# A change to a kernel

A Trainium2 kernel in raw Bass. Each change is traced through the code before it is run; then its result is given, and at the end why.

## The inputs

From the reference program:

~~~python
D_MODEL = 1024
BATCH = 1
SEQ = 512
DEPTH = 1
CHUNK = 64
Q_BLOCK = 128
ROPE_THETA = 500000.0
EPS = 1e-6
NEG = -1e30
MLA_HEADS = 8
MLA_Q_LORA = 384
MLA_KV_LORA = 256
MLA_NOPE = 64
MLA_ROPE = 32
MLA_V = 64
DSA_HEADS = 8
DSA_HEAD_DIM = 64
DSA_ROT = DSA_HEAD_DIM // 4
IDX_HEADS = 8
IDX_DIM = 64
IDX_ROT = IDX_DIM // 4
DSA_TOPK_MAX = 256
N_GROUPS = 8
EXPERTS_PER_GROUP = 4
N_EXPERTS = N_GROUPS * EXPERTS_PER_GROUP
EXPERT_FF = 256
TOPK_IN_GROUP = 2
IN_SIZES = (
    MLA_Q_LORA,
    MLA_KV_LORA,
    MLA_ROPE,
    DSA_HEADS * DSA_HEAD_DIM,
    DSA_HEADS * DSA_HEAD_DIM,
    DSA_HEADS * DSA_HEAD_DIM,
    IDX_HEADS * IDX_DIM,
    IDX_DIM,
    IDX_HEADS,
    D_MODEL,
    D_MODEL,
)
IN_WIDTH = sum(IN_SIZES)
N_META = 16
CONV_WIDTH = D_MODEL
CONV_KERNEL = 31
RWKV_HEAD = 64
RWKV_HEADS = D_MODEL // RWKV_HEAD
RWKV_WIDTH = RWKV_HEADS * RWKV_HEAD
DECAY_LORA = 64
ICLR_LORA = 64
GATE_LORA = 160
D_FF = 2816
FFN_KERNEL = 3
ALPHA = (2.0 * DEPTH) ** 0.25
def setup_inputs(seed=0):
    out = dict(first_inputs(seed))
    for name, value in second_inputs(seed + 1).items():
        if name != "x":
            out[name + "_2"] = value
    return out
def setup_inputs(seed=0):
    import zlib
    import numpy as np
    out = dict(_drawn_inputs(seed))
    spreads = {}
    factors = {'mla_q_norm_g': 2.944, 'b_router_group': 2.857, 'b_router_expert': 3.609}
    for name, (base, spread) in spreads.items():
        noise = np.random.default_rng([zlib.crc32(name.encode()), seed]).standard_normal(out[name].shape)
        drawn = base * np.exp(spread * noise) if base else spread * noise
        out[name] = __import__('jax').numpy.asarray(drawn.astype(out[name].dtype))
    for name, factor in factors.items():
        out[name] = (out[name] * factor).astype(out[name].dtype)
    return out
~~~

## The kernel

This version passes the check below. Parts that the changes do not touch are left out, as marked.

~~~python
from contextlib import ExitStack
import numpy as np
import concourse.bass as bass
from concourse import mybir
F32 = mybir.dt.float32
F32R = mybir.dt.float32r
ALU = mybir.AluOpType
ACT = mybir.ActivationFunctionType
AX = mybir.AxisListType.X
P = 128
D = 1024
KD = D // P
T1 = 512
# ... lines 14 to 24 left out
N_EXP, FF = 32, 256
# ... lines 26 to 28 left out
NF = D_FF // P
ALPHA = 2.0 ** 0.25
RH = 16
CH = 64
# ... lines 33 to 207 left out
def program(nc, x_t, slabs, moe_slabs, params_d, router_bias, const0, const1, const2, out):
    top = ExitStack()
    with top:
        count = [0]
        first_sems = []
        def sem(name, first=None):
            count[0] += 1
            if first is None:
                return top.enter_context(nc.semaphore(name))
            first_sems.append(nc.alloc_semaphore(name=name))
            return first_sems[-1]
        def sbt(ctx, name, shape, dt=F32):
            return ctx.enter_context(nc.sbuf_tensor(name, shape, dt))
        def block():
            return nc.Block(no_gpsimd_drain=True)
        h_d = nc.dram_tensor("h_spill", [P, KD, T2], F32, kind="Internal").ap()
# ... lines 224 to 226 left out
        acc = [top.enter_context(nc.psum_tensor(f"acc{j}", [P, 2, 512], F32)) for j in range(4)]
# ... lines 228 to 233 left out
        def link(e, eng, ins):
            c = chains[e]
            c[1] += 1
            ins.then_inc(c[0], 1)
            eng.wait_ge(c[0], c[1])
        def k0(name, n=P, at=0):
            return c0[:, C0[name] + at:C0[name] + at + n]
# ... lines 241 to 251 left out
        def load_slabs(sp, name=None):
# ... lines 253 to 379 left out
        def normalize(tag, src, dst, kt, t, mean, gain, bias=None, eps=EPS_RMS, func=None, sent=None):
# ... lines 381 to 386 left out
            with ExitStack() as ctx:
# ... lines 388 to 390 left out
                with block() as b:
# ... lines 392 to 406 left out
                    def _(act):
# ... lines 408 to 415 left out
                        nc.scalar.activation(fold(std[:, :], t), A(1, t), ACT.Sqrt,
                                             bias=k0("eps", 1, eps)).then_inc(rooted, 1)
                        if centre:
                            for k in range(kt):
                                wait(act, scaled, k + 1)
                                ins = nc.scalar.activation(dst(k), dst(k), func or ACT.Identity, scale=gain(k),
                                                           bias=bias(k))
                                if sent:
                                    ins.then_inc(sent[0], 1)
# ... lines 425 to 451 left out
        def first_block(xt):
            with ExitStack() as c1x:
# ... lines 454 to 457 left out
                with block() as b:
                    @b.sync
                    def _(sp):
                        sp.dma_start(xt[:, :, :], x_t).then_inc(loaded, 16)
# ... lines 462 to 475 left out
        def enter_second(xt, h, c2):
# ... lines 477 to 479 left out
            with ExitStack() as ex, block() as b:
# ... lines 481 to 511 left out
                def _(act):
                    act.wait_ge(scaled, 1)
                    for k in range(KD):
                        nc.scalar.activation(h[:, k, META:T2], xt[:, k, :], ACT.Copy, scale=pcol("final_norm_g", k)).then_inc(scaled, 1)
                    for k in range(4):
                        nc.scalar.activation(sqx[k][:, :], xt[:, k, :], ACT.Square).then_inc(x_sq, 1)
                    for k in range(KD):
# ... lines 519 to 522 left out
                        if k < 4:
                            act.wait_ge(x_summed, k + 1)
                            nc.scalar.activation(sqx[k][:, :], xt[:, k + 4, :], ACT.Square).then_inc(x_sq, 1)
# ... lines 526 to 531 left out
                def _(dve):
                    tt = nc.vector.tensor_tensor
                    dve.wait_ge(meaned, 1)
                    for k in range(KD):
                        tt(fold(h[:, k, :], T2), fold(h[:, k, :], T2), A(0, T2), ALU.subtract).then_inc(centred, 1)
# ... lines 537 to 540 left out
                    tt(fold(root[:, :], T2), A(1, T2), fold(ease[:, :], T2), ALU.add).then_inc(under, 1)
# ... lines 542 to 544 left out
                    for k in range(KD):
                        tt(h[:, k, :], h[:, k, :], root[:, :], ALU.mult).then_inc(normed, 1)
        def attention_part(att, xt, h, k1):
# ... lines 548 to 551 left out
            gb = sbt(att, "gb", [P, KD, T1])
# ... lines 553 to 576 left out
            with ExitStack() as px:
# ... lines 578 to 584 left out
                with block() as b:
                    sq = lambda i: gb[:, i % 4, :]
                    std = lambda i: gb[:, 4 + i, :]
                    prod = [gb[:, 6, :], gb[:, 7, :]]
# ... lines 589 to 627 left out
                    def _(act):
                        w.begin(act, ["c_q"], hx)
                        def root(j, n):
                            act.wait_ge(c_summed, n)
                            nc.scalar.activation(std(j), acc[2 + j][:, 1, :], ACT.Sqrt, bias=k0("eps", 1, EPS_RMS)).then_inc(c_root, 1)
# ... lines 633 to 670 left out
                logit_ready, logit_out, rel_used = sem("logit_ready", True), sem("logit_out", True), sem("rel_used", True)
                g_ready, g_out = sem("gates_ready", True), sem("gates_out", True)
# ... lines 673 to 683 stand in the diff
                            for u in which:
                                qt, hd = units[u]
                                nk, r0 = (qt + 1) * P, 64 * (hd % 2)
                                if u >= 4:
# ... lines 688 to 694 stand in the diff
                    @b.scalar
                    def _(act):
                        def relus(which):
# ... lines 698 to 714 stand in the diff
                        for u, (qt, hd) in enumerate(units):
                            nk, s = (qt + 1) * P, sel[qt]
# ... lines 717 to 726 stand in the diff
                                continue
                            dve.wait_ge(rel_used, u + 1)
                            link("dve", dve, nc.vector.memset(s[0:64, nk - 64:nk], NEG))
# ... lines 730 to 795 left out
            with ExitStack() as px, block() as b:
# ... lines 797 to 809 left out
                def _(dve):
                    ax.dve(dve)
                    bx.dve(dve)
                    for i in range(16):
                        dve.wait_ge(oy_ready, i + 1)
                        d, g = (h, ga) if i < 8 else (gb, gb)
# ... lines 816 to 818 left out
                def _(pool):
                    w.all_pool(pool, ["w_o_a", "w_o_b"])
                    for i in range(8):
                        pool.wait_ge(oy_out, 9 + i)
                        link("pool", pool, nc.gpsimd.tensor_tensor(h[:, i, :], h[:, i, :], gb[:, i, :], ALU.add))
# ... lines 824 to 826 left out
        def out_projection(xt, h):
            xo_ready, xo_out = sem("xo_ready", True), sem("xo_out", True)
            with ExitStack() as px, block() as b:
# ... lines 830 to 840 left out
                def _(dve):
                    yx.dve(dve)
                    for i in range(8):
                        dve.wait_ge(xo_ready, i + 1)
                        nc.vector.tensor_tensor(xt[:, i, :], xt[:, i, :], acc[i % 4][:, 0, :],
# ... lines 846 to 853 left out
        def attend(kinds):
# ... lines 855 to 858 left out
            with ExitStack() as ax, block() as b:
# ... lines 860 to 868 left out
                def _(pe):
# ... lines 870 to 876 left out
                    def turn(p):
                        for h_ in two:
                            pe.wait_ge(scaled, 2 * p + h_ + 1)
                            if p >= 1:
                                pe.wait_ge(pt_out, 2 * p + h_ - 1)
                            for kt in range(pairs[p][1] + 1):
                                mm = nc.tensor.transpose(acc[2][:, h_, kt * P:(kt + 1) * P],
                                                         sc[p % 2][h_][:, kt * P:(kt + 1) * P], k0("ident"))
                            mm.then_inc(pt_ready, 1)
# ... lines 886 to 955 left out
        def route(h, k1, h_tok, comb, rank, passes):
# ... lines 957 to 959 left out
            with ExitStack() as rx, block() as b:
# ... lines 961 to 980 left out
                def _(pe):
# ... lines 982 to 987 left out
                    for i in range(8):
# ... lines 989 to 991 left out
                        for q in range(4):
                            mm = nc.tensor.transpose(acc[i % 4][:, 1, q * P:(q + 1) * P],
                                                     h[:, 4 * half + q, tok * P:(tok + 1) * P], k0("ident"))
# ... lines 995 to 998 left out
                            nc.tensor.matmul(acc[0][:, 0, 8 * tok:8 * tok + 8], k1("before" if t == tok else "ones"),
                                             hot[:, t, :], start=(t == 0), stop=(t == tok))
# ... lines 1001 to 1004 left out
                def _(dve):
                    v = nc.vector
                    L = lambda ins: link("dve", dve, ins)
# ... lines 1008 to 1013 left out
                    def first_best(x, top, n, rev, tmp, best, signal=None):
# ... lines 1015 to 1018 left out
                        ins = v.tensor_tensor(best, tmp, bc(9, n), ALU.is_equal)
                        if signal is None:
                            L(ins)
                        else:
                            ins.then_inc(signal, 1)
# ... lines 1024 to 1071 left out
        def experts(mx, xt, h, k1):
# ... lines 1073 to 1082 left out
            unused_found, fetched, x_turned, put_back = sem("unused_found", True), sem("rows_fetched", True), sem("rows_turned", True), sem("rows_back", True)
            g_hi, g_lo, c_copied, y_out = sem("g_hi", True), sem("g_lo", True), sem("c_copied", True), sem("y_out", True)
            silued, hid_made, hid_turned = sem("silued", True), sem("hid_made", True), sem("hid_turned", True)
            hid_hi, hid_lo, moved_on, stepped = sem("hid_hi", True), sem("hid_lo", True), sem("moved_on", True), sem("pool_stepped", True)
            y_free = sem("y_free", True)
            bank = lambda i: acc[i // 2][:, i % 2, :]
            I32 = mybir.dt.int32
            with ExitStack() as ex, block() as b:
                ringm = [sbt(ex, f"moe_ring{j}", [P, 1024]) for j in range(AHEAD)]
                whi = [sbt(ex, f"moe_whi{j}", [P, 1024], F32R) for j in range(AHEAD)]
                wlo = [sbt(ex, f"moe_wlo{j}", [P, 1024], F32R) for j in range(AHEAD)]
# ... lines 1094 to 1099 left out
                sl, hid = [[sbt(ex, f"{n}{i}", [P, FF]) for i in range(2)] for n in ("silu", "hid")]
                hidt = [[sbt(ex, f"hid_t{i}_{n}", [P, FF], F32R) for n in ("hi", "lo")] for i in range(2)]
# ... lines 1102 to 1132 left out
                def _(pe):
# ... lines 1134 to 1139 left out
                    def turn_rows(n):
                        pe.wait_ge(fetched, n * 16 + 16)
                        for k in range(KD):
                            mm = nc.tensor.transpose(bank(5 + k // 4)[:, k % 4 * P:k % 4 * P + P], rows[:, k * P:(k + 1) * P], k0("ident"))
                            if k % 4 == 3:
                                mm.then_inc(x_turned, 1)
                    def body(n, g):
# ... lines 1147 to 1149 left out
                        def gate_up(e):
                            if e >= 2:
                                pe.wait_ge(hid_made, n * 4 + e - 1)
                            for i in range(4):
# ... lines 1154 to 1157 left out
                                        mm = mmul(bank(e % 2), x[:, k * P:(k + 1) * P], w[:, q * 512:q * 512 + 512],
                                                  start=(k == 0 and m == 0), stop=(k == KD - 1 and m == 2))
                                mm.then_inc(w_used, 1)
                        def turn(e):
                            pe.wait_ge(hid_made, n * 4 + e + 1)
                            if e > 0:
                                pe.wait_ge(hid_lo, n * 4 + e)
                            for f in range(2):
                                mm = nc.tensor.transpose(bank(4)[:, f * P:(f + 1) * P], hid[e % 2][:, f * P:(f + 1) * P], k0("ident"))
                            mm.then_inc(hid_turned, 1)
                        def down(e):
                            if e == 0:
                                pe.wait_ge(y_out, n * 2 + 2)
                            pe.wait_ge(hid_lo, n * 4 + e + 1)
                            for f in range(2):
                                hi, lo = slab(number["down", e, f])
                                x_hi_, x_lo_ = hidt[e % 2]
# ... lines 1175 to 1181 left out
                        pe.wait_ge(c_copied, n + 1)
                        list_slots(n + 1, bass.ds(g + 1, 1))
# ... lines 1184 to 1194 stand in the diff
                        down(3)
                    list_slots(0, slice(0, 1))
# ... lines 1197 to 1199 left out
                def _(act):
                    cp_ = lambda d, s_: nc.scalar.activation(d, s_, ACT.Copy)
                    def slots(n):
                        for i in range(2):
                            act.wait_ge(x_turned, n * 2 + i + 1)
                            cp_(hg[0][:, 512 * i:512 * i + 512], bank(5 + i)).then_inc(g_hi, 1)
                    def weights(n):
                        act.wait_ge(listed, n + 1)
                        act.wait_ge(index_made, n + 1)
                        cp_(cs[:, :], bank(7)[:, 0:4]).then_inc(c_copied, 1)
                    def body(n, g):
# ... lines 1211 to 1213 left out
                        def silu(e):
                            act.wait_ge(w_used, n * PER + number["gate_up", e, 3] + 1)
                            if e >= 2:
                                act.wait_ge(hid_made, n * 4 + e - 1)
                            nc.scalar.activation(sl[e % 2][:, :], bank(e % 2)[:, 0:FF], ACT.Silu).then_inc(silued, 1)
                        def turn(e):
                            act.wait_ge(hid_turned, n * 4 + e + 1)
                            cp_(hidt[e % 2][0][:, :], bank(4)[:, 0:FF]).then_inc(hid_hi, 1)
                        rounds(0, 4)
                        silu(0)
                        rounds(4, 8)
                        silu(1)
# ... lines 1226 to 1237 stand in the diff
                        act.wait_ge(hid_made, n * 4 + 4)
                        weights(n + 1)
                        act.wait_ge(w_used, n * PER + PER)
                        act.wait_ge(y_free, n + 1)
                        for i in range(2):
                            cp_(ys[:, i * 512:i * 512 + 512], bank(2 + i)).then_inc(y_out, 1)
# ... lines 1244 to 1251 left out
                def _(dve):
                    tt = nc.vector.tensor_tensor
                    def make_onehot(group):
                        for t in range(4):
                            ins = nc.vector.tensor_scalar(gm[:, t, :], k1("iota"), rank[:, t, group], None, ALU.is_equal)
                        ins.then_inc(onehot, 1)
# ... lines 1258 to 1264 left out
                    def slots(n):
                        for i in range(2):
                            dve.wait_ge(g_hi, n * 2 + i + 1)
                            at = slice(512 * i, 512 * i + 512)
                            tt(hg[1][:, at], bank(5 + i), hg[0][:, at].bitcast(F32), ALU.subtract).then_inc(g_lo, 1)
                    def body(n, g):
                        def rests(lo, hi):
                            for u in range(lo, hi):
                                rest_slab(dve, tt, n, u + AHEAD)
                        def hidden(e):
# ... lines 1275 to 1279 left out
                            nc.vector.scalar_tensor_tensor(out=hid[e % 2][:, :], in0=sl[e % 2][:, :], scalar=cs[:, e:e + 1],
                                                           in1=bank(e % 2)[:, FF:2 * FF], op0=ALU.mult,
                                                           op1=ALU.mult).then_inc(hid_made, 1)
                        def turn(e):
                            dve.wait_ge(hid_hi, n * 4 + e + 1)
                            tt(hidt[e % 2][1][:, :], bank(4)[:, 0:FF], hidt[e % 2][0][:, :].bitcast(F32),
                               ALU.subtract).then_inc(hid_lo, 1)
                        rests(0, 4)
                        hidden(0)
                        dve.wait_ge(index_kept, n + 1)
                        indices(n + 1)
                        make_onehot(bass.ds(g + 2, 1))
                        rests(4, 8)
                        hidden(1)
# ... lines 1294 to 1305 stand in the diff
                    def next_pass(ps):
                        for half in range(2):
# ... lines 1308 to 1314 left out
                    for u in range(AHEAD):
                        rest_slab(dve, tt, 0, u)
# ... lines 1317 to 1340 left out
            with ExitStack() as ex, block() as b:
# ... lines 1342 to 1350 left out
                def _(pe):
                    for t in range(4):
                        pe.wait_ge(came[t], 16)
                    for k in range(KD):
                        if k >= 4:
                            pe.wait_ge(m_added, k - 3)
                        for t in range(4):
                            mm = nc.tensor.transpose(bank(k % 4)[:, t * P:(t + 1) * P], mt[t][:, k * P:(k + 1) * P], k0("ident"))
                        mm.then_inc(m_turned, 1)
                @b.vector
                def _(dve):
                    for k in range(KD):
                        dve.wait_ge(m_turned, k + 1)
                        nc.vector.tensor_tensor(xt[:, k, :], xt[:, k, :], bank(k % 4), ALU.add).then_inc(m_added, 1)
        def second_block(h, c2):
            def k2(name, n=CH, at=0):
                return c2[:, C2[name] + at:C2[name] + at + n]
            with ExitStack() as rx:
                mixers(rx, h, k2)
            ffn(h)
        def mixers(rx, h, k2):
            spilled = sem("spilled")
            wa, xg = sbt(rx, "wa", [P, T2]), sbt(rx, "xg", [P, 2, T2])
            r, k, v = (sbt(rx, n, [P, KD, T2]) for n in ("rw_r", "rw_k", "rw_v"))
            with ExitStack() as cx:
# ... lines 1376 to 1381 left out
                with ExitStack() as gx, block() as b:
                    sg = [sbt(gx, f"glu_sg{i}", [P, T2]) for i in range(2)]
# ... lines 1384 to 1417 left out
                rw_dest = ([r[:, i, :] for i in range(8)] + [k[:, i, :] for i in range(8)]
                           + [v[:, i, :] for i in range(8)] + [wa[:, :]] + [xg[:, i, :] for i in range(2)])
# ... lines 1420 to 1422 left out
                with ExitStack() as tx, block() as b:
# ... lines 1424 to 1456 left out
                    def _(dve):
# ... lines 1458 to 1460 left out
                        def conv(n):
# ... lines 1462 to 1465 left out
                            if j == 0:
                                ins = nc.vector.tensor_scalar(csum(q), x, tap(q, 0), par[:, o_b + q:o_b + q + 1], ALU.mult, ALU.add)
                            else:
                                d = fold(cv[:, q, :], T2) if j == TAPS - 1 else csum(q)
                                ins = nc.vector.scalar_tensor_tensor(out=d, in0=x, scalar=tap(q, j), in1=csum(q),
                                                                     op0=ALU.mult, op1=ALU.add)
                            ins.then_inc(tapped, 1)
# ... lines 1473 to 1492 left out
                normalize("lnconv", lambda q: cv[:, q, :], lambda q: cv[:, q, :], KD, T2, k0("mean1024"),
                          lambda q: pcol("conv_ln_g", q), lambda q: pcol("conv_ln_b", q), EPS_LN, ACT.Silu)
                ya_out, ya_done = sem("ya_out"), sem("ya_done")
                with ExitStack() as px, block() as b:
# ... lines 1497 to 1517 left out
                    def _(sp):
                        load_slabs(sp, "conv_out")
                        sp.dma_start(h_d, h[:, :, :]).then_inc(spilled, 16)
# ... lines 1521 to 1523 left out
            with ExitStack() as wx:
                a, wc = sbt(wx, "rw_a", [P, KD, T2]), sbt(wx, "rw_wc", [P, KD, 8])
                kk = h
# ... lines 1527 to 1533 stand in the diff
            sq_made, sq_used, rooted, bounded, inverted, owned = (sem("kk_" + n) for n in ("sq", "summed", "root", "bounded", "inverted", "owned"))
            spread, kk_made, scr_made, key_made, scanned = (sem("kk_" + n) for n in ("spread", "made", "scr", "key", "scanned"))
# ... lines 1536 to 1538 left out
            with ExitStack() as nx, block() as b:
# ... lines 1540 to 1547 left out
                of_heads = lambda i: k2("heads", 16, 16 * i)
# ... lines 1549 to 1605 left out
                def _(dve):
                    tt = nc.vector.tensor_tensor
# ... lines 1608 to 1613 left out
                    for i in range(8):
# ... lines 1615 to 1618 left out
                        nc.vector.tensor_tensor_scan(lw[:, i, :], k2("resets", T2), lw[:, i, :], 0.0, ALU.mult,
# ... lines 1620 to 1622 left out
                        tt(k[:, i, :], k[:, i, :], scr[:, i, :], ALU.mult).then_inc(key_made, 1)
                    for i in range(8):
# ... lines 1625 to 1628 left out
                        tt(r[:, i, :], r[:, i, :], e[:, :], ALU.mult)
# ... lines 1630 to 1636 left out
                def _(pool):
                    tt = nc.gpsimd.tensor_tensor
                    nc.gpsimd.tensor_copy(own[:, :, :], k0("ident")[0:16, 0:16].unsqueeze(2).to_broadcast([16, 16, 64])).then_inc(owned, 1)
                    for i in range(8):
                        pool.wait_ge(kk_made, i + 1)
                        pool.wait_ge(scr_made, i + 1)
                        tt(a[:, i, :], a[:, i, :], kk[:, i, :], ALU.mult).then_inc(b_made, 1)
                    for i in range(8):
                        pool.wait_ge(e_dn, i + 1)
                        pool.wait_ge(key_made, i + 1)
                        tt(k[:, i, :], k[:, i, :], ed[i % 2][:, :], ALU.mult)
                        pool.wait_ge(b_made, i + 1)
                        tt(a[:, i, :], a[:, i, :], ed[i % 2][:, :], ALU.mult).then_inc(dn_used, 1)
# ... lines 1650 to 1653 left out
        def recurrence(r, k, v, kk, a, o, wc, k2):
# ... lines 1655 to 1658 left out
            X_, M_, MT_, BACK = 0, 2, 4, 6
# ... lines 1660 to 1663 left out
            def counts():
# ... lines 1665 to 1672 left out
                def back(ti, i):
# ... lines 1674 to 1734 left out
            def did(ins, who, *key):
                sent[who] += 1
                assert plan[who][key] == sent[who], (who, key)
                ins.then_inc(sems[who], 1)
            chunk0 = lambda ti: 2 * ti
            with ExitStack() as nx, block() as b:
# ... lines 1741 to 1751 left out
                def _(pe):
# ... lines 1753 to 1866 left out
                    def back(ti, i):
# ... lines 1868 to 1874 left out
                    def tail(ti):
                        t0, n, chunks, nl = tiles[ti]
                        def turn(w, g, out_bank):
                            for q in range(4):
                                mm = nc.tensor.transpose(bank(out_bank)[0:n, q * P:(q + 1) * P],
                                                         arrays[w][:, 4 * g + q, t0:t0 + n], k0("ident"))
                            did(mm, "pe", ti, "tm", w, g)
# ... lines 1882 to 1943 left out
                    for i in range(N_PIECES):
                        back(NT - 1, i)
                @b.scalar
                def _(act):
                    cp_ = lambda d, s_: nc.scalar.activation(d, s_, ACT.Copy)
                    def front(ti):
                        for u in two:
# ... lines 1951 to 1953 left out
                            did(cp_(at[u][:, :, :], eight(bank(X_ + u))), "act", ti, "at", u)
                    def back(ti, i):
# ... lines 1956 to 1961 left out
                        did(cp_(o[:, :, t], eight(bank(BACK + 1))[:, :, 0:cn]), "act", ti, "ys", j_)
                    def tail(ti):
                        n = tiles[ti][1]
                        def turned(w, from_bank):
                            after(act, "pe", ti, "tm", w, 0)
                            did(cp_(tm[w][0:n, 0:512], bank(from_bank)[0:n, :]), "act", ti, "tm", w, 0)
                        turned(TM_V, BACK)
                        turned(TM_A, X_)
                        for u in two:
                            after(act, "pe", ti, "z", u)
                            did(cp_(z[u][:, :, :], eight(bank(M_ + u))), "act", ti, "z", u)
                        turned(TM_B, BACK)
                        turned(TM_K, X_)
                        for u in two:
                            after(act, "pe", ti, "u0", u)
                            did(cp_(uv[u][:, :, :], eight(bank(M_ + u))), "act", ti, "u0", u)
                        for c in range(len(tiles[ti][2])):
                            after(act, "pe", ti, "g", c)
                            did(cp_(gt[c][:, :, :], eight(bank(MT_ + c))), "act", ti, "g", c)
                    front(0)
                    for ti in range(NT):
                        nl = tiles[ti][3]
                        for l in range(1, nl):
                            for u in two:
                                after(act, "pe", ti, "x", u, l)
                                did(cp_(X[u][:, :, :], eight(bank(X_ + u))), "act", ti, "x", u, l)
                            if ti:
                                back(ti - 1, l - 1)
                        if ti:
                            for i in range(nl - 1, N_PIECES):
                                back(ti - 1, i)
# ... lines 1993 to 1995 left out
                    for i in range(N_PIECES):
                        back(NT - 1, i)
                @b.vector
                def _(dve):
                    tt = nc.vector.tensor_tensor
                    def front(ti):
                        for u in two:
                            after(dve, "pe", ti, "m0", u)
                            link("dve", dve, tt(M[u][:, :, :], eight(bank(M_ + u)), mask("level0_low"), ALU.mult))
                            did(tt(M[u][:, :, :], M[u][:, :, :], mask("eye"), ALU.add), "dve", ti, "m0", u)
                        for u in two:
                            after(dve, "pe", ti, "mt0", u)
                            did(tt(MT[u][:, :, :], eight(bank(MT_ + u)), mask("levels"), ALU.mult), "dve", ti, "mt0", u)
                    def back(ti, i):
                        name, j_ = piece_of(ti, i)
                        if name == "u":
# ... lines 2012 to 2014 left out
                            for u in two:
                                ins = tt(uv[u][rows, :, :], uv[u][rows, :, :], eight(bank(BACK + u)[rows, :]), ALU.add)
                            did(ins, "dve", ti, "u", j_)
                        elif name == "s" and ti < NT - 1:
# ... lines 2019 to 2021 left out
                            link("dve", dve, tt(sn[:, :, :], s[:, :, :], eight(bank(BACK)), ALU.add))
                            did(tt(sn[:, :, :], sn[:, :, :], wc[:, :, cg:cg + 1].to_broadcast([P, 8, 64]), ALU.mult),
                                "dve", ti, "s", j_)
                            after(dve, "dve", ti, "s", j_)
                        elif name == "y":
                            for c, (c0_, cn) in enumerate(tiles[ti][2]):
# ... lines 2028 to 2030 left out
                                did(tt(o[:, :, t], o[:, :, t], eight(bank(BACK + c))[:, :, 0:cn], ALU.add), "dve", ti, "y", c)
                    def tail(ti):
                        n = tiles[ti][1]
                        for u in two:
                            after(dve, "pe", ti, "aak", u)
                            did(tt(aak[u][:, :, :], eight(bank(M_ + u)), mask("strict"), ALU.mult), "dve", ti, "aak", u)
# ... lines 2037 to 2039 left out
                        for name, d, from_bank in (("ark", ark, X_), ("arb", arb, BACK)):
                            for u in two:
                                after(dve, "pe", ti, name, u)
                                did(tt(d[u][:, :, :], eight(bank(from_bank + u)), mask("incl"), ALU.mult), "dve", ti, name, u)
                    link("dve", dve, nc.vector.memset(S[0][:, :, :], 0.0))
                    front(0)
                    for ti in range(NT):
                        nl = tiles[ti][3]
                        for l in range(1, nl):
                            if ti:
                                back(ti - 1, l - 1)
                            for u in two:
# ... lines 2052 to 2054 left out
                                if l < nl - 1:
                                    tt(M[u][:, :, :], M[u][:, :, :], eight(bank(M_ + u)), ALU.add)
                                did(tt(MT[u][:, :, :], MT[u][:, :, :], eight(bank(MT_ + u)), ALU.add), "dve", ti, "m", u, l)
                        if ti:
                            for i in range(nl - 1, N_PIECES):
                                back(ti - 1, i)
# ... lines 2061 to 2063 left out
                    for i in range(N_PIECES):
                        back(NT - 1, i)
                @b.gpsimd
                def _(pool):
                    tt = nc.gpsimd.tensor_tensor
                    def off_diagonal(ti, u, l):
                        did(tt(OT[l % 2][u][:, :, :], at[u][:, :, :], mask("levels", l), ALU.mult), "pool", ti, "ot", u, l)
                    for ti in range(NT):
# ... lines 2072 to 2074 left out
                        for u in two:
                            after(pool, "dve", ti, "mt0", u)
                            did(tt(MT[u][:, :, :], MT[u][:, :, :], mask("eye"), ALU.add), "pool", ti, "mti", u)
                        for l in range(2, tiles[ti][3]):
                            for u in two:
                                if l > 2:
# ... lines 2081 to 2087 stand in the diff
            added, g_ready, gated, sig = (sem("gn_" + n) for n in ("added", "g_ready", "gated", "sig"))
            with ExitStack() as nx, block() as b:
                view = lambda i: xt[:, 2 * i:2 * i + 2, :].rearrange("p a t -> p (a t)")[:, 0:T2]
                sq, prod = [view(0), view(1)], [view(2), view(3)]
                root = sbt(nx, "gn_root", [16, T2])
                of_heads = lambda i: k2("heads", 16, 16 * i)
# ... lines 2094 to 2097 left out
                def _(pe):
# ... lines 2099 to 2105 left out
                    for i in range(8):
                        if i >= 2:
                            pe.wait_ge(centred, i - 1)
                        over(i % 2, k0("mean64"), o[:, i, :]).then_inc(meaned, 1)
# ... lines 2110 to 2112 left out
                        over(3, k0("ones64"), prod[i % 2]).then_inc(bonus, 1)
# ... lines 2114 to 2124 left out
                    def gate(i):
                        if i >= 2:
                            pe.wait_ge(gated, i - 1)
                        for q in range(2):
                            mm = over(2 + i % 2, ring[(n + q) % RING][:, i * P:(i + 1) * P], xg[:, q, :], P, q == 0, q == 1)
# ... lines 2130 to 2139 left out
                def _(act):
                    nc.scalar.activation(xg[:, :, :], xg[:, :, :], ACT.Sigmoid).then_inc(sig, 1)
# ... lines 2142 to 2147 left out
                    nc.scalar.activation(fold(root[:, :], T2), A(2, T2, 16), ACT.Sqrt,
                                         bias=k0("eps", 1, EPS_GN)[0:16, :]).then_inc(rooted, 1)
# ... lines 2150 to 2154 left out
                def _(dve):
                    tt = nc.vector.tensor_tensor
# ... lines 2157 to 2159 left out
                    def gate(i):
                        dve.wait_ge(added, i + 1)
                        dve.wait_ge(g_ready, i + 1)
                        tt(fold(o[:, i, :], T2), fold(o[:, i, :], T2), A(2 + i % 2, T2), ALU.mult).then_inc(gated, 1)
                    product(0)
                    for i in range(8):
                        dve.wait_ge(meaned, i + 1)
                        tt(fold(o[:, i, :], T2), fold(o[:, i, :], T2), A(i % 2, T2), ALU.subtract).then_inc(centred, 1)
# ... lines 2168 to 2172 left out
                        tt(fold(v[:, i, :], T2), fold(v[:, i, :], T2), A(3, T2), ALU.mult).then_inc(bonus_read, 1)
                    dve.wait_ge(rooted, 1)
                    nc.vector.reciprocal(root[:, :], root[:, :]).then_inc(inverted, 1)
                    for i in range(8):
                        dve.wait_ge(spread, i + 1)
                        tt(fold(o[:, i, :], T2), fold(o[:, i, :], T2), A(i % 2, T2), ALU.mult).then_inc(scaled, 1)
# ... lines 2179 to 2183 left out
                def _(pool):
                    nc.gpsimd.tensor_copy(own[:, :, :], k0("ident")[0:16, 0:16].unsqueeze(2).to_broadcast([16, 16, 64])).then_inc(owned, 1)
                    for i in range(8):
                        pool.wait_ge(shifted, i + 1)
                        nc.gpsimd.tensor_tensor(o[:, i, :], o[:, i, :], v[:, i, :], ALU.add).then_inc(added, 1)
# ... lines 2189 to 2195 stand in the diff
            with ExitStack() as px, block() as b:
                hx = Operand(px, "mg", KD, T2)
                w = Weights(px, "mg")
# ... lines 2199 to 2215 stand in the diff
                        nc.scalar.activation(fold(gb[:, i, :], T2), A(i % 4, T2), ACT.Sigmoid,
                                             bias=pcol("b_gate", 8 + i)).then_inc(g_out, 1)
# ... lines 2218 to 2224 left out
            with ExitStack() as px, block() as b:
# ... lines 2226 to 2236 left out
                def _(dve):
                    ox.dve(dve)
                    for i in range(8):
                        dve.wait_ge(o_ready, i + 1)
                        nc.vector.tensor_tensor(fold(gb[:, i, :], T2), fold(gb[:, i, :], T2), A(i % 4, T2),
                                                ALU.mult).then_inc(o_out, 1)
                @b.gpsimd
                def _(pool):
# ... lines 2245 to 2247 left out
                    for i in range(8):
# ... lines 2249 to 2251 left out
                        nc.gpsimd.tensor_tensor(y[:, i, :], y[:, i, :], gb[:, i, :], ALU.add).then_inc(y_done, 1)
# ... lines 2253 to 2282 left out
            normalize("ln1", ht, ht, KD, T2, k0("mean1024"), lambda q: pcol("ln1_g", q), lambda q: pcol("ln1_b", q), EPS_LN)
        def ffn(h):
            up_ready, up_read, tapped, silued, hid_made = (sem("ff_" + n) for n in ("up_ready", "up_read", "tapped", "silued", "hid"))
            dn_ready, dn_out, stored = sem("ff_dn_ready"), sem("ff_dn_out"), sem("out_stored")
            with ExitStack() as fx:
                hid = sbt(fx, "ff_hid", [P, NF, T2])
                with ExitStack() as ux, block() as b:
# ... lines 2290 to 2334 left out
                    def _(pool):
# ... lines 2336 to 2338 left out
                        for f in range(NF):
# ... lines 2340 to 2342 left out
                            nc.gpsimd.tensor_tensor(hid[:, f, :], t[2 * f % 4][:, :], t[(2 * f + 1) % 4][:, :],
# ... lines 2344 to 2381 left out
        with ExitStack() as second:
            with ExitStack() as first:
                xt = first.enter_context(nc.sbuf_tensor("xt", [P, KD, T1], F32, side="right"))
# ... lines 2385 to 2401 left out
~~~

## The check

Each version is built for the chip and then run in the instruction-level simulator with its race detector on. The run must end, and the outputs must be finite and agree with the reference within bounds. A version can fail by a data race, a semaphore race, a deadlock, NaN or inf, wrong values, a read of memory that it has not written, or a refusal by the build. The simulator fills memory that was never written with NaN and refuses most reads of bytes that still belong to an earlier tile.

## Change 1, to the kernel above

~~~diff
--- before.py
+++ after.py
@@ -673,11 +673,11 @@
                 g_names = ["g_a", "g_b"]
                 g_dests = [ga[:, i, :] for i in range(8)] + [gb[:, i, :] for i in range(8)]
                 with ExitStack() as ix, block() as b:
-                    rel = [sbt(ix, f"rel{i}", [P, T1]) for i in range(4)]
+                    rel = [sbt(ix, f"rel{i}", [P, T1]) for i in range(4)] + [gb[:, 4 + i, :] for i in range(4)]
                     best = sbt(ix, "best", [P, 8])
                     units = [(qt, hd) for qt in range(1, 4) for hd in range(HEADS)]
-                    logits_after = {5: range(16, 20), 6: range(20, 24)}
-                    relus_after = {4: range(12, 16), 5: range(16, 20), 11: range(20, 24)}
+                    logits_after = {4: range(20, 24)}
+                    relus_after = {3: range(16, 20), 4: range(20, 24)}
                     @b.tensor
                     def _(pe):
                         def logits(which):
@@ -688,7 +688,7 @@
                                     pe.wait_ge(logit_out, u - 3)
                                 nc.tensor.matmul(acc[u % 4][:, 1, 0:nk], qi[r0:r0 + 64, hd // 2, qt * P:(qt + 1) * P],
                                                  ki[r0:r0 + 64, 0:nk], start=True, stop=True).then_inc(logit_ready, 1)
-                        logits(range(16))
+                        logits(range(20))
                         for j, name in enumerate(g_names):
                             pe_tiles(pe, w, name, KD, 8, hx, T1, g_ready, g_out, first=8 * j,
                                      then=lambda i: logits(logits_after.get(i, ())))
@@ -698,17 +698,19 @@
                             for u in which:
                                 nk = (units[u][0] + 1) * P
                                 act.wait_ge(logit_ready, u + 1)
-                                if u >= 4:
-                                    act.wait_ge(rel_used, u - 3)
-                                nc.scalar.activation(rel[u % 4][:, 0:nk], acc[u % 4][:, 1, 0:nk], ACT.Relu,
+                                if u >= 8:
+                                    act.wait_ge(rel_used, u - 7)
+                                nc.scalar.activation(rel[u % 8][:, 0:nk], acc[u % 4][:, 1, 0:nk], ACT.Relu,
                                                      scale=HD ** -0.5).then_inc(logit_out, 1)
                         def take(i):
                             act.wait_ge(g_ready, i + 1)
+                            if i == 12:
+                                act.wait_ge(rel_used, 24)
                             nc.scalar.activation(g_dests[i], acc[i % 4][:, 0, :], ACT.Sigmoid).then_inc(g_out, 1)
                             relus(relus_after.get(i, ()))
                         for n in slab_range("g_a")[:2]:
                             w.act(act, n)
-                        relus(range(12))
+                        relus(range(16))
                         tile_loop(act, w, [(name, KD, 8) for name in g_names], take)
                     @b.vector
                     def _(dve):
@@ -717,10 +719,10 @@
                             dve.wait_ge(logit_out, u + 1)
                             wt = wi[:, qt, hd:hd + 1]
                             if hd == 0:
-                                ins = nc.vector.tensor_scalar(s[:, :], rel[u % 4][:, 0:nk], wt, None, ALU.mult)
+                                ins = nc.vector.tensor_scalar(s[:, :], rel[u % 8][:, 0:nk], wt, None, ALU.mult)
                             else:
                                 dve.wait_ge(rel_used, u)
-                                ins = nc.vector.scalar_tensor_tensor(out=s[:, :], in0=rel[u % 4][:, 0:nk], scalar=wt,
+                                ins = nc.vector.scalar_tensor_tensor(out=s[:, :], in0=rel[u % 8][:, 0:nk], scalar=wt,
                                                                      in1=s[:, :], op0=ALU.mult, op1=ALU.add)
                             ins.then_inc(rel_used, 1)
                             if hd < HEADS - 1:
@@ -1184,11 +1186,11 @@
                         gate_up(1)
                         turn(0)
                         gate_up(2)
+                        turn(1)
                         down(0)
-                        turn(1)
+                        turn(2)
                         gate_up(3)
                         turn_rows(n + 1)
-                        turn(2)
                         down(1)
                         turn(3)
                         down(2)
@@ -1226,12 +1228,12 @@
                         turn(0)
                         rounds(8, 12)
                         silu(2)
+                        turn(1)
                         rounds(12, 14)
-                        turn(1)
+                        turn(2)
                         rounds(14, 18)
                         silu(3)
                         slots(n + 1)
-                        turn(2)
                         rounds(18, 20)
                         turn(3)
                         rounds(20, 22)
@@ -1294,12 +1296,12 @@
                         turn(0)
                         rests(8, 12)
                         hidden(2)
+                        turn(1)
                         rests(12, 14)
-                        turn(1)
+                        turn(2)
                         rests(14, 18)
                         hidden(3)
                         slots(n + 1)
-                        turn(2)
                         rests(18, 20)
                         turn(3)
                         rests(20, 24)
@@ -1527,7 +1529,7 @@
                 decay_and_keys(wa, r, k, v, kk, a, wc, k2)
                 recurrence(r, k, v, kk, a, a, wc, k2)
                 with ExitStack() as gx:
-                    group_norm_and_gate(sbt(gx, "gn_scratch", [P, KD, T1]), r, k, v, a, xg, k2)
+                    group_norm_and_gate(sbt(gx, "gn_scratch", [P, KD, T1]), r, k, v, a, xg, k2, h)
                 merge(h, r, k, a)
         def decay_and_keys(wa, r, k, v, kk, a, wc, k2):
             tanhed, up_ready, up_read = sem("tanhed"), sem("wu_ready"), sem("wu_read")
@@ -2081,7 +2083,7 @@
                                     after(pool, "pe", ti, "x", u, l - 2)
                                 off_diagonal(ti, u, l)
                     pool.wait_ge(pool_did, len(plan["pool"]))
-        def group_norm_and_gate(xt, r, k, v, o, xg, k2):
+        def group_norm_and_gate(xt, r, k, v, o, xg, k2, h):
             meaned, centred, squared, varred, rooted = (sem("gn_" + n) for n in ("meaned", "centred", "squared", "varred", "rooted"))
             inverted, spread, scaled, shifted = (sem("gn_" + n) for n in ("inverted", "spread", "scaled", "shifted"))
             prod_made, bonus, bonus_read = (sem("gn_" + n) for n in ("prod", "bonus", "bonus_read"))
@@ -2189,7 +2191,10 @@
                     pool.wait_ge(added, 8)
                 @b.sync
                 def _(sp):
+                    h_back = sem("gn_h_back")
+                    sp.dma_start(h[:, :, :], h_d).then_inc(h_back, 16)
                     load_slabs(sp, "g_up")
+                    sp.wait_ge(h_back, 16)
         def merge(h, y, gb, o):
             back = sem("unspilled")
             g_ready, g_out, o_ready, o_out, y_done = (sem("mg_" + n) for n in ("g_ready", "g_out", "o_ready", "o_out", "y_done"))
@@ -2199,17 +2204,14 @@
                 hx.start(lambda q: h[:, q, :])
                 @b.sync
                 def _(sp):
-                    sp.dma_start(h[:, :, :], h_d).then_inc(back, 16)
-                    sp.wait_ge(back, 16)
                     sp.dma_start(y[:, :, :], y_d).then_inc(back, 16)
                     load_slabs(sp, "gate_b")
-                    sp.wait_ge(back, 32)
+                    sp.wait_ge(back, 16)
                 @b.tensor
                 def _(pe):
                     pe_tiles(pe, w, "gate_b", KD, 8, hx, T2, g_ready, g_out)
                 @b.scalar
                 def _(act):
-                    act.wait_ge(back, 16)
                     w.begin(act, ["gate_b"], hx)
                     def take(i):
                         act.wait_ge(g_ready, i + 1)
~~~

### Trace

1. The hunks in order.
- H1: `rel` grows from 4 to 8 entries; entries 4..7 are `gb[:, 4..7, :]`. `logits_after` and `relus_after` get new keys.
- H2: PE issues `logits(range(20))` before the gate tiles. Banks `acc[u % 4][:, 1]`, semaphores `logit_out`, `logit_ready`.
- H3: ACT relu writes `rel[u % 8]` and waits `rel_used >= u - 7`; `take(12)` waits `rel_used >= 24`; `relus(range(16))` up front.
- H4: DVE reads `rel[u % 8]`.
- H5: PE expert body, `turn(1)` before `down(0)`, `turn(2)` before `gate_up(3)`. `bank(4)`, `hid`.
- H6, H7: the same moves on ACT and DVE. `hidt[0]`, `hidt[1]`, `hid_hi`, `hid_lo`.
- H8 to H10: `h` is passed to `group_norm_and_gate`, whose SP reloads `h` from `h_d` on new semaphore `h_back`.
- H11: `merge` drops the `h` reload and ACT's wait on `back`; the final wait becomes 16.

2. Coverage of units. `units` has 3 × 8 = 24 entries. PE: 0..19 up front, 20..23 after tile 4. ACT: 0..15, 16..19 after `take(3)`, 20..23 after `take(4)`. Each unit appears once and ascending, so the counts `u + 1` still name unit u. `gb[:, 4 + i, :]` is [128, 512] fp32 SBUF, the shape of the other entries, and the largest `nk` is 512.

3. Can the relu loop deadlock? Logit u needs relu u-4; relu u needs DVE unit u-8. PE logit 19 needs `logit_out >= 16`, relu 15, which ACT issues up front after `rel_used >= 8`, DVE unit 7, which needs only relu 7. Relus 16..19 follow `take(3)`; their logits are already issued. Logit 20 after tile 4 needs `logit_out >= 17`, relu 16, after `take(3)`, which needs tile 3, earlier on PE. Logit 23 needs relu 19, likewise. Relu 23 needs `rel_used >= 16`, DVE unit 15. No cycle among the printed waits; the bodies of `pe_tiles` and `tile_loop` are left out.

4. Slot reuse in `rel`. Relu 8 overwrites `rel[0]` after `rel_used >= 1`; relu 12 overwrites `gb[:, 4]` after `rel_used >= 5`, unit 4's read; relu 23 overwrites `gb[:, 7]` after `rel_used >= 16`, unit 15's read. Each wait names the last reader.

5. Do the gate sigmoids clobber `gb[:, 4..7]`? `g_dests[12..15]` are those slices. `take(12)` waits `rel_used >= 24`, reached once DVE has read unit 23; takes 13..15 follow in ACT's stream. All relus are issued by `take(4)`, so 24 is reachable. Takes 8..11 write `gb[:, 0..3]`, outside `rel`. Earlier users `std` and `prod` belong to the previous block. Closed by `act.wait_ge(rel_used, 24)`.

6. Expert body, new PE order for group n: `gate_up(1)`, `turn(0)`, `gate_up(2)`, `turn(1)`, `down(0)`, `turn(2)`, `gate_up(3)`, `turn_rows`, `down(1)`, `turn(3)`, `down(2)`, `down(3)`. The buffers `hidt` are two deep: `hidt[e % 2]`, so experts 0 and 2 share `hidt[0]`.
- Reader: `down(0)` takes `x_hi_, x_lo_ = hidt[e % 2]` into its matmuls.
- Writers for expert 2: ACT `cp_(hidt[e % 2][0][:, :], bank(4)[:, 0:FF])` after `hid_turned >= 4n+3`; DVE `tt(hidt[e % 2][1]...)` after `hid_hi >= 4n+3`.
Does the earlier `turn(2)` overwrite `hidt[0]` while `down(0)` still reads it? `hid_turned` reaches 4n+3 on completion of the last transpose of PE `turn(2)`, which is issued after the matmuls of `down(0)`. The Trainium skill, "TensorE: Matmul & The Clock Gate", states that matmuls start and end in program order and that a transpose is a matmul; only LDWEIGHTS is pulled ahead, which makes a weight read earlier, not later. The increment therefore follows `down(0)`, and the ACT write and the chained DVE write follow it.

7. `hidt[1]`, experts 1 and 3. `turn(1)` of group n writes it; the previous reader is `down(3)` of group n-1, earlier on PE than `turn(1)`. `turn(3)` comes after `down(1)` as before. The same completion order covers both. Does `down(0)` still see its data? It waits `hid_lo >= 4n+1`, and `turn(1)` touches only `hidt[1]`. `down(1)` waits `hid_lo >= 4n+2`, `down(2)` 4n+3.

8. `bank(4)` and `hid`. PE `turn(e)` waits `hid_lo >= 4n+e`, DVE's read of the previous transpose, which itself follows ACT's read through `hid_hi`. For e = 2: 4n+2, DVE `turn(1)`. The three engines never hold the bank together. `turn(2)` waits `hid_made >= 4n+3` before reading `hid[0]`. `hidden(3)` rewrites `hid[1]`; DVE has already passed `hid_hi >= 4n+2` in its `turn(1)`, which follows PE's read of `hid[1]`. `hidden(2)` keeps its place after `turn(0)`.

9. Deadlock in the new order, n = 0. PE `turn(1)` needs `hid_made >= 2` and `hid_lo >= 1`: DVE `hidden(1)`, `turn(0)`, both before `rests(8, 12)`. ACT `silu(2)` needs `gate_up(2)` done, which precedes PE `turn(1)`; ACT `turn(1)` then needs `hid_turned >= 2`. DVE `hidden(2)`, `turn(1)` follow. PE `down(0)` uses slabs 12, 13; ACT `rounds(12, 14)` and DVE `rests(12, 14)` sit at the matching place, after their `turn(1)`. PE `turn(2)` needs `hid_made >= 3`, `hid_lo >= 2`, both issued before `rests(12, 14)`. ACT and DVE `turn(2)` precede `rounds(14, 18)` and `rests(14, 18)`, as PE `turn(2)` precedes `gate_up(3)`. These prepare slabs `u + AHEAD`, so the slabs of `gate_up(3)` depend on earlier rounds; with `AHEAD` at least 1, each needed round precedes or matches the same stage. The three streams keep one common order. The bodies of `rounds` and `rest_slab` are left out.

10. The moved reload of `h`. `kk = h`, last used in `recurrence`, whose block ends before the group-norm block opens. The printed lines of `group_norm_and_gate` use `o`, `v`, `xg`, `xt`, `root`, `own`; it had no `h` or `kk` parameter before, so the reload has no rival there. `h_d` was written in the `conv_out` block on `spilled`; the wait on it is left out, and the reload still lies blocks later. `h_back` has one DMA, and `sp.wait_ge(h_back, 16)` holds SP before the block ends.

11. `merge`. The removed waits were `sp.wait_ge(back, 16)` and `act.wait_ge(back, 16)`, both guarding `h`, now complete a block earlier. `back` carries one DMA, the load of `y`, and the closing wait of 16 matches it. `y` is `r`, whose readers ran in earlier blocks; the printed reader of the new `y` is Pool in the next block. Lines 2218 to 2224 are left out; a leftover wait for 32 there would hang, but none is printed.

12. Weighing. No printed line yields a fault. The riskiest new accesses are the sigmoid into `gb[:, 4..7]`, closed by `act.wait_ge(rel_used, 24)`, and the earlier rewrite of `hidt[0]`, closed by `hid_turned` on PE `turn(2)` after `down(0)`. The residual risk lies in the omitted slab and `merge` lines. The version is expected to pass.

Verdict before the run: it passes the check (chance of passing: 80 in 100).

### Result

The version passed the check. It also gave the right result on a Trainium2 chip.

## Why change 1 passed

A near version failed with a data race:

~~~text
PsumBankConflict: PSUM bank conflict (core 0): PE WRITE(acc2) and the earlier Activation READ(acc2) both use PSUM bank 4, partitions 0-31, and nothing orders them: the earlier instruction is Activation instruction #485 and engine PE is only synchronized with Activation instructions through #482.
Prior Instruction I-5875 : ACT Activation wait:S[hid_turned]>=R[Activation_tmp_5872] out=[dt.float32r@hid_t1_hi_set:[[256, 128], [1, 256]]] in=[dt.float32@acc2_set+256:[[1024, 128], [1, 256]], 0, 1, 0] func=ActivationFunctionType.Copy  update:S[hid_hi]++1
[cut]
~~~

From that version to this one (the hunks that bear on the fault; 3 others are left out):

~~~diff
--- before.py
+++ after.py
@@ -1089,5 +1089,4 @@
             y_free = sem("y_free", True)
             bank = lambda i: acc[i // 2][:, i % 2, :]
-            hbank = lambda e: bank(4)[:, e % 2 * FF:e % 2 * FF + FF]
             I32 = mybir.dt.int32
             with ExitStack() as ex, block() as b:
@@ -1164,8 +1163,8 @@
                         def turn(e):
                             pe.wait_ge(hid_made, n * 4 + e + 1)
-                            if e > 1:
-                                pe.wait_ge(hid_lo, n * 4 + e - 1)
+                            if e > 0:
+                                pe.wait_ge(hid_lo, n * 4 + e)
                             for f in range(2):
-                                mm = nc.tensor.transpose(hbank(e)[:, f * P:(f + 1) * P], hid[e % 2][:, f * P:(f + 1) * P], k0("ident"))
+                                mm = nc.tensor.transpose(bank(4)[:, f * P:(f + 1) * P], hid[e % 2][:, f * P:(f + 1) * P], k0("ident"))
                             mm.then_inc(hid_turned, 1)
                         def down(e):
@@ -1222,5 +1221,5 @@
                         def turn(e):
                             act.wait_ge(hid_turned, n * 4 + e + 1)
-                            cp_(hidt[e % 2][0][:, :], hbank(e)).then_inc(hid_hi, 1)
+                            cp_(hidt[e % 2][0][:, :], bank(4)[:, 0:FF]).then_inc(hid_hi, 1)
                         rounds(0, 4)
                         silu(0)
@@ -1286,5 +1285,5 @@
                         def turn(e):
                             dve.wait_ge(hid_hi, n * 4 + e + 1)
-                            tt(hidt[e % 2][1][:, :], hbank(e), hidt[e % 2][0][:, :].bitcast(F32),
+                            tt(hidt[e % 2][1][:, :], bank(4)[:, 0:FF], hidt[e % 2][0][:, :].bitcast(F32),
                                ALU.subtract).then_inc(hid_lo, 1)
                         rests(0, 4)
~~~

The tightest place is PSUM `bank(4)` in the expert body, where `turn(1)` and `turn(2)` moved earlier on PE, ACT and DVE. What keeps it right is `if e > 0: pe.wait_ge(hid_lo, n * 4 + e)`. PE transposes into the bank only after DVE has read the previous expert's result, and that DVE read waited on `hid_hi`, so ACT's copy has finished too. For e = 0 the same order comes from the previous group's `down(3)`, which waits on `hid_lo` for that group's last expert.

The near version split the bank into two column halves with `hbank(e)` and weakened the wait to `if e > 1: pe.wait_ge(hid_lo, n * 4 + e - 1)`. PE `turn(2)` then waits for `hid_lo >= 4n+1`, expert 0's read, while expert 1's readers may still be on the other half. The message names that ACT read: `hid_t1_hi_set` from `acc2_set+256`, which is `hbank(1)` or `hbank(3)`. The PE write is not printed; it is likely `turn(2)` against ACT `turn(1)`, since the weakened wait of `turn(2)` does not cover expert 1's reads, while `turn(3)` still waits for `hid_lo >= 4n+2`.

The deciding rule comes from the Trainium skill, "PSUM — Partial Sum Buffer", and agrees with the message: two engines on one bank and quadrant collide even at disjoint columns, so the guard must be by bank, not by address. The near version on a chip: not run. The version forecast also gave the right result on a chip.

The trace in hindsight. The forecast was right. Step 8 decided it: it traced `hid_lo >= 4n+e` through `hid_hi` for `bank(4)`, the wait that the near version weakened. Step 12 ranked `gb[:, 4..7]` and `hidt[0]` as riskiest and did not name the bank. Step 8 is false in one point: it gives the wait for every e, but `if e > 0` skips it for `turn(0)`, which the `hid_lo` wait of the previous group's `down(3)` orders instead. Steps 3 and 9 rested on left-out bodies (`pe_tiles`, `tile_loop`, `rounds`, `rest_slab`, the value of `AHEAD`); step 10 on the unseen wait on `spilled` and on blocks ending in a barrier; step 11 on unseen `merge` lines. The run ended with no race, which settles those doubts, including a leftover wait for 32 on `back`.

To carry over. When transposes or matmuls into a shared PSUM bank are reordered or given separate column ranges, check that each PE write waits for every ACT and DVE read of that bank and quadrant, not only for reads of the same columns.
